# A change to a kernel

A Trainium2 kernel in raw Bass. Each change is traced through the code before it is run; then its result is given, and at the end why.

## The inputs

From the reference program:

~~~python
D_MODEL = 1024
BATCH = 1
SEQ = 512
DEPTH = 2
DEC_BATCH = 1
DEC_SEQ = 32
PAST_LEN = 1024
CHUNK = 64
N_EVEN = (DEPTH + 1) // 2
N_ODD = DEPTH // 2
EPS = 1e-6
A_CHUNK = 128
A_WIDTH = D_MODEL // 2
A_HEADS = 4
A_GROUP = A_WIDTH // A_HEADS
B_HEAD_DIM = 64
B_Q_HEADS = (D_MODEL // 2) // B_HEAD_DIM
B_KV_HEADS = 2
B_GROUPS = B_Q_HEADS // B_KV_HEADS
B_WINDOW = 128
B_WIN_CHUNKS = B_WINDOW // CHUNK
B_QW = B_Q_HEADS * B_HEAD_DIM
B_KW = B_KV_HEADS * B_HEAD_DIM
ROPE_DIMS = B_HEAD_DIM // 4
ROPE_THETA = 500000.0
AB_IN = 2 * A_WIDTH + B_QW + 2 * B_KW
AB_OUT = A_WIDTH + B_QW
C_WINDOWS = (2, 4, 8, 16)
C_GROUPS = len(C_WINDOWS)
C_GROUP = D_MODEL // C_GROUPS
C_HIST = max(C_WINDOWS) - 1
D_FF = -(-8 * D_MODEL // (3 * 256)) * 256
kernel_name = 'hybrid_streaming_encoder_step'
_drawn_inputs = setup_inputs
def setup_inputs(seed: int = 0) -> dict:
    key = jax.random.key(seed)
    ks = jax.random.split(key, 18)
    f32 = jnp.float32
    nrm = lambda k, shape, s: jax.random.normal(k, shape, f32) * s
    return {
        'x_prompt': nrm(ks[0], (BATCH, SEQ, D_MODEL), 1.0),
        'x_sample': nrm(ks[1], (DEC_BATCH, DEC_SEQ, D_MODEL), 1.0),
        'cache_b_k': nrm(ks[2], (N_EVEN, DEC_BATCH, B_WINDOW, B_KV_HEADS, B_HEAD_DIM), 1.0),
        'cache_b_v': nrm(ks[3], (N_EVEN, DEC_BATCH, B_WINDOW, B_KV_HEADS, B_HEAD_DIM), 1.0),
        'state_c_pool': nrm(ks[4], (N_ODD, DEC_BATCH, C_HIST, D_MODEL), 1.0),
        'norm_g': 1.0 + nrm(ks[5], (DEPTH, 4, D_MODEL), 0.05),
        'ab_w_in': nrm(ks[6], (N_EVEN, D_MODEL, AB_IN), D_MODEL ** -0.5),
        'a_ln_g': 1.0 + nrm(ks[7], (N_EVEN, A_WIDTH), 0.05),
        'a_ln_b': nrm(ks[8], (N_EVEN, A_WIDTH), 0.02),
        'a_ws': nrm(ks[9], (N_EVEN, A_HEADS, A_CHUNK, A_CHUNK), A_CHUNK ** -0.5),
        'a_bs': 1.0 + nrm(ks[10], (N_EVEN, A_HEADS, A_CHUNK), 0.05),
        'b_sinks': nrm(ks[11], (N_EVEN, B_Q_HEADS), 0.5),
        'ab_w_out': nrm(ks[12], (N_EVEN, AB_OUT, D_MODEL), AB_OUT ** -0.5),
        'c_w': nrm(ks[13], (N_ODD, C_GROUPS, C_GROUP, C_GROUP), C_GROUP ** -0.5),
        'c_scale': 1.0 + nrm(ks[14], (N_ODD, D_MODEL), 0.05),
        'ffn_w_in': nrm(ks[15], (DEPTH, D_MODEL, 2 * D_FF), D_MODEL ** -0.5),
        'ffn_w_out': nrm(ks[16], (DEPTH, D_FF, D_MODEL), D_FF ** -0.5),
    }
def setup_inputs(seed=0):
    import zlib
    import numpy as np
    out = dict(_drawn_inputs(seed))
    spreads = {}
    factors = {'a_ln_b': 2.956, 'b_sinks': 8.0}
    for name, (base, spread) in spreads.items():
        noise = np.random.default_rng([zlib.crc32(name.encode()), seed]).standard_normal(out[name].shape)
        drawn = base * np.exp(spread * noise) if base else spread * noise
        out[name] = __import__('jax').numpy.asarray(drawn.astype(out[name].dtype))
    for name, factor in factors.items():
        out[name] = (out[name] * factor).astype(out[name].dtype)
    return out
~~~

## The kernel

This version passes the check below. Parts that the changes do not touch are left out, as marked.

~~~python
from contextlib import ExitStack
import concourse.bass as bass
import numpy as np
from concourse import mybir
F32 = mybir.dt.float32
F32R = mybir.dt.float32r
ACT = mybir.ActivationFunctionType
ALU = mybir.AluOpType
AX = mybir.AxisListType
P = 128
D = 1024
KC = D // P
SEQ, DEC, PAST = 512, 32, 1024
TOK = SEQ + DEC
# ... lines 15 to 17 left out
CHUNK = 64
NCH = SEQ // CHUNK
HD = 64
AW = 512
AH = 4
NQ, NKV = 8, 2
# ... lines 24 to 29 left out
SCALE = HD ** -0.5
TILES = [(t * P, P) for t in range(SEQ // P)] + [(SEQ, DEC)]
NT = len(TILES)
EXT = HIST + SEQ + HIST + DEC
EXP, EXS = HIST, 2 * HIST + SEQ
# ... lines 35 to 42 stand in the diff
U_FO = (U_FI[0] + 2 * FC, U_FI[1] + 2 * FC)
U_C = U_FO[0] + 4 * KC
U_END = U_FO[1] + 4 * KC
NRAW, NSPLIT = 2, 4
# ... lines 47 to 54 left out
def unit_dmas(m):
    if U_IN + 6 <= m < U_IN + 10:
# ... lines 57 to 73 left out
def build(nc, x_prompt, x_sample, cache_k, cache_v, state, norm_g, ab_w_in, ln_g, ln_b, a_ws, a_bs, b_sinks,
          ab_w_out, c_w, c_scale, ffn_w_in, ffn_w_out, constants,
          y_p, y_s, bk_p, bv_p, cp_p, bk_s, bv_s, cp_s, av_s):
    with ExitStack() as ctx:
        def sb(name, shape, dt=F32, scope=ctx):
            return scope.enter_context(nc.sbuf_tensor(name, shape, dt))
        def sem(name):
            return ctx.enter_context(nc.semaphore(name))
        ps = ctx.enter_context(nc.psum_tensor("ps", [P, 8 * 512], F32))
        def flat(b, c0, n, p=P):
            return ps[0:p, b * 512 + c0:b * 512 + c0 + n]
        def pair(b):
            return ps[:, b * 512:(b + 2) * 512].rearrange("p (b n) -> p b n", b=2)[:, :, 0:HALF]
        def halves(ap):
            return ap.rearrange("p (b n) -> p b n", b=2)
        h = sb("h", [P, KC, TOK])
        xhi = sb("xhi", [P, KC, TOK], F32R)
        with ExitStack() as used:
            xlo = sb("xlo", [P, KC, TOK], F32R, used)
# ... lines 93 to 97 left out
        r_pre = sb("r_pre", [P, TOK])
        acc_post = sb("acc_post", [P, TOK])
        acc_pre = sb("acc_pre", [P, TOK])
        tmp = sb("tmp", [P, 2, TOK])
        tmp2 = sb("tmp2", [P, 2, TOK])
        ident = sb("ident", [P, P])
# ... lines 104 to 106 left out
        rstd = sb("rstd", [P, NT])
# ... lines 108 to 110 left out
        def gain(layer, j, k):
            c = (layer * 4 + j) * KC + k
            return gains[:, c:c + 1]
        def scale_c(k):
            return gains[:, 64 + k:65 + k]
        with ExitStack() as ab:
# ... lines 117 to 119 left out
            u_raw = ab_sb("u_raw", [P, AH, TOK])
            gated = ab_sb("gated", [P, AH, TOK])
            va = ab_sb("va", [P, NT, AW])
            ln_gb = ab_sb("ln_gb", [P, 2, AW])
            bs_b = ab_sb("bs_b", [P, AH, P])
            cossin = ab_sb("cossin", [P, 2, TOK])
            q_r = ab_sb("q_r", [P, 4 * TOK])
            k_r = ab_sb("k_r", [P, TOK])
            v_t = ab_sb("v_t", [P, 4, P])
            v_even = ab_sb("v_even", [P, 4, P])
            v_s = ab_sb("v_s", [P, P])
            k_s = ab_sb("k_s", [P, P])
            wm_t = ab_sb("wm_t", [P, AH, P])
# ... lines 133 to 149 left out
        with ExitStack() as first:
            x_tok = sb("x_tok", [P, NT, D], F32, first)
            gain_rows = sb("gain_rows", [72, P], F32, first)
            ws = sb("ws", [P, AH, P], F32, first)
            k_cache = sb("k_cache", [CHUNK, P], F32, first)
# ... lines 155 to 168 left out
        w_loaded = [sem(f"w_loaded{i}") for i in range(NRAW)]
        w_hi, w_lo, w_used = sem("w_hi"), sem("w_lo"), sem("w_used")
        x_loaded = [sem(f"x_loaded{i}") for i in range(NT)]
        ident_loaded, gains_loaded, rope_loaded = sem("ident_loaded"), sem("gains_loaded"), sem("rope_loaded")
        ws_loaded, bs_loaded, ln_loaded = sem("ws_loaded"), sem("bs_loaded"), sem("ln_loaded")
        sinks_loaded, kc_loaded, vc_loaded = sem("sinks_loaded"), sem("kc_loaded"), sem("vc_loaded")
        hist_loaded, inverse_loaded = sem("hist_loaded"), sem("inverse_loaded")
        set_up, set_sample, set_stats, set_gaps = sem("set_up"), sem("set_sample"), sem("set_stats"), sem("set_gaps")
        gains_turned, gains_ready = sem("gains_turned"), sem("gains_ready")
        x_turned, h_first, x_squared = sem("x_turned"), sem("h_first"), sem("x_squared")
        ws_turned, wm_ready, kc_turned, kc_ready = sem("ws_turned"), sem("wm_ready"), sem("kc_turned"), sem("kc_ready")
        sum_ready, rms_ready, rstd_ready = sem("sum_ready"), sem("rms_ready"), sem("rstd_ready")
        rstd_spread, r_ready = sem("rstd_spread"), sem("r_ready")
        z_evacuated, acc_zeroed, acc_added = sem("z_evacuated"), sem("acc_zeroed"), sem("acc_added")
        z_scaled, h_added, h_squared, pre_added = sem("z_scaled"), sem("h_added"), sem("h_squared"), sem("pre_added")
        normed, x_hi, x_lo = sem("normed"), sem("x_hi"), sem("x_lo")
        va_gelu, va_stats, va_bn, ln_rms_ready = sem("va_gelu"), sem("va_stats"), sem("va_bn"), sem("ln_rms_ready")
        ln_rstd_ready, va_normed, va_scaled, va_ready = sem("ln_rstd_ready"), sem("va_normed"), sem("va_scaled"), sem("va_ready")
        v_evacuated, rope_swapped, rope_sined, rope_cosined = sem("v_evacuated"), sem("rope_swapped"), sem("rope_sined"), sem("rope_cosined")
        rope_done, k_s_ready, k_turned, k_out_ready = sem("rope_done"), sem("k_s_ready"), sem("k_turned"), sem("k_out_ready")
        gate_done, gate_biased, sinks_ready = sem("gate_done"), sem("gate_biased"), sem("sinks_ready")
        scored, s_masked, topped, peaked = sem("scored"), sem("s_masked"), sem("topped"), sem("peaked")
        shifted, sink_shifted, exp_done, summed = sem("shifted"), sem("sink_shifted"), sem("exp_done"), sem("summed")
# ... lines 192 to 197 stand in the diff
        dif_early, dif_ready, win_read = sem("dif_early"), sem("dif_ready"), sem("win_read")
        pool_first = sem("pool_first")
        y_turned, y_ready_act, y_ready_dve = sem("y_turned"), sem("y_ready_act"), sem("y_ready_dve")
        y_stored, out_stored = sem("y_stored"), sem("out_stored")
# ... lines 202 to 286 left out
        def _(pe):
# ... lines 288 to 303 left out
            def spread(n):
                pe.wait_ge(rstd_ready, n + 1)
                for t, (t0, w) in enumerate(TILES):
                    if n == 0:
                        lhs, rhs = rstd[0:w, t:t + 1].broadcast_to([w, P]), ident[0:w, 0:w]
                    else:
                        lhs, rhs = rstd[:, t:t + 1].broadcast_to([P, P]), ident[:, P - w:P]
                    mm = pe.matmul(flat(6, P + t0, w), lhs, rhs, start=True, stop=True)
                mm.then_inc(rstd_spread, 1)
            pe.wait_ge(ident_loaded, 16)
            pe.wait_ge(gains_loaded, 32)
            pe.transpose(flat(7, 0, 72), gain_rows[:, :], ident[0:72, 0:72]).then_inc(gains_turned, 1)
            for k in range(KC):
                if k >= 4:
                    pe.wait_ge(h_first, k - 3)
                if k == 3:
                    pe.wait_ge(gains_ready, 1)
                for t, (t0, n) in enumerate(TILES):
                    if k == 0:
# ... lines 323 to 339 stand in the diff
                pe.wait_ge(w_lo, m + 1)
                pe.wait_ge(x_lo, 2 * j + 2)
                for t, (t0, n) in enumerate(TILES):
                    for c in range(2):
                        k = 2 * j + c
                        mm = product(flat(t, 0, AW, n), xhi[:, k, t0:t0 + n], xlo[:, k, t0:t0 + n],
# ... lines 346 to 351 stand in the diff
            for t, (t0, n) in enumerate(TILES):
                if t == NT - 1:
                    pe.wait_ge(va_gelu, NT)
                out = flat(5, t * P, P) if t < NT - 1 else flat(4, 0, P, n)
                for k in range(KC):
                    mm = product(out, xhi[:, k, t0:t0 + n], xlo[:, k, t0:t0 + n],
                                 whi[:, s, k * P:(k + 1) * P], wlo[:, s, k * P:(k + 1) * P], k == 0, k == KC - 1)
            mm.then_inc(w_used, 1)
# ... lines 360 to 367 stand in the diff
                    mm = both_halves(bank, m, k, xhi, xlo, k, k == 0, k == KC - 1)
                mm.then_inc(w_used, 1)
            pe.wait_ge(va_ready, NT)
            for a in range(AH):
# ... lines 372 to 376 left out
                for t, (t0, n) in enumerate(TILES):
                    mm = pe.matmul(flat(bank, t0, n), va[0:n, t, a * P:(a + 1) * P], wm_t[0:n, a, 0:n],
# ... lines 379 to 383 left out
            pe.transpose(flat(5, P, P, DEC), k_r[:, SEQ:TOK], ident[:, :]).then_inc(k_turned, 1)
            def scores(c):
# ... lines 386 to 393 left out
                if c == NCH:
                    pe.wait_ge(k_s_ready, 1)
                    pe.wait_ge(kc_ready, 1)
# ... lines 397 to 399 left out
                else:
                    for g in range(NKV):
                        r = slice(g * HD, (g + 1) * HD)
                        for j in range(2):
# ... lines 404 to 411 left out
                            if c:
                                mm = pe.matmul(flat(bank + g, col + CHUNK, CHUNK), lhs, k_r[r, (c - 1) * CHUNK:c * CHUNK],
                                               start=True, stop=True)
                mm.then_inc(scored, 1)
            def turn_probs(c):
# ... lines 417 to 421 left out
                w = CHUNK if c == 0 else P
                for j in range(2 if c == NCH else 4):
                    mm = pe.transpose(flat(6, j * P, P, w), s_sb[:, c % 2, j * P:j * P + w], ident[:, :])
                mm.then_inc(p_turned, 1)
            def weigh_values(c):
                pe.wait_ge(p_t_ready, c + 1)
# ... lines 428 to 434 stand in the diff
                w = CHUNK if c == 0 else P
                for g in range(NKV):
                    cols = slice(g * HD, (g + 1) * HD)
                    v = v_s[:, cols] if c == NCH else v_t[:, c // 2, cols] if c % 2 else v_even[0:w, c // 2, cols]
# ... lines 439 to 442 left out
            def u_step(n):
                t, k = divmod(n, KC)
                m = U_IN + 10 + t
                if k == 0:
# ... lines 447 to 449 left out
                    else:
                        pe.wait_ge(u_evacuated, t)
                mm = both_halves(0, m, k, xhi, xlo, k, k == 0, k == KC - 1)
                if k == KC - 1:
                    mm.then_inc(w_used, 1)
# ... lines 455 to 463 left out
            def mixer_out(m, j, i, first):
# ... lines 465 to 471 left out
                mm.then_inc(w_used, 1)
# ... lines 473 to 477 left out
            def ffn_layer(layer, n_post):
                base = U_FI[layer]
                xb = 8 * (2 * layer + 1)
                for k in range(KC):
                    pe.wait_ge(x_lo, xb + k + 1)
                    for j in range(3):
# ... lines 484 to 486 left out
                        if k == KC - 1:
                            mm.then_inc(w_used, 1)
# ... lines 489 to 492 left out
                pe.wait_ge(r_ready, n_post + 2)
                for k in range(KC):
                    mm = both_halves(6, base + 3, k, xhi, xlo, k, k == 0, k == KC - 1)
                mm.then_inc(w_used, 1)
                with pe.Fori(1, FC // 2) as i:
                    for j in range(4):
# ... lines 499 to 503 left out
                        mm.then_inc(w_used, 1)
                pe.wait_ge(gu_scaled, FC * (layer + 1))
                base = U_FO[layer]
                with pe.Fori(0, KC // 2) as i:
                    for d in range(2):
                        pe.wait_ge(z_evacuated, i * 2 + (8 * (2 * layer + 1) + d - 1))
                        for j, (a, b) in enumerate(PIECES):
# ... lines 511 to 515 left out
                            mm.then_inc(w_used, 1)
# ... lines 517 to 535 left out
            for e in range(2 * len(GROUPS)):
# ... lines 537 to 540 left out
                if o == 0:
                    pe.wait_ge(w_lo, m + 1)
                    pe.wait_ge(x_lo, 16 + 2 * (j + 1))
# ... lines 544 to 556 left out
                if o:
                    mm.then_inc(w_used, 1)
# ... lines 559 to 564 left out
            for k in range(KC):
                pe.wait_ge(h_added, 24 + k + 1)
                if k == 0:
                    pe.wait_ge(r_ready, 8)
# ... lines 569 to 577 left out
        def _(act):
            def hi_part(m, i=0, step=0):
                if step:
                    act.wait_ge(w_loaded[m % NRAW], i * (16 * step // NRAW) + loaded(m))
                    act.wait_ge(w_used, i * step + (m - NSPLIT + 1))
                else:
                    act.wait_ge(w_loaded[m % NRAW], loaded(m))
                    if m >= NSPLIT:
                        act.wait_ge(w_used, m - NSPLIT + 1)
                n = unit_columns(m)
                act.activation(whi[:, m % NSPLIT, 0:n], raw[:, m % NRAW, 0:n], ACT.Copy).then_inc(w_hi, 1)
            def root(n):
# ... lines 590 to 595 left out
                act.activation(rms[:, :], src, ACT.Sqrt, scale=1.0 / D, bias=eps[:, :]).then_inc(rms_ready, 1)
            def keep_spread(n, dst):
                act.wait_ge(rstd_spread, n + 1)
                act.activation(dst[:, :], flat(6, P, TOK), ACT.Copy).then_inc(r_ready, 1)
            def warm(func):
                act.activation(warmed[:, :], eps[:, :], func)
            act.dma_start(ident[:, :], constants[:, 0:P]).then_inc(ident_loaded, 16)
            act.dma_start(gain_rows[0:64, :], norm_g.rearrange("l j (k p) -> (l j k) p", p=P)).then_inc(gains_loaded, 16)
            act.dma_start(gain_rows[64:72, :], c_scale[0].rearrange("(k p) -> k p", p=P)).then_inc(gains_loaded, 16)
            act.dma_start(ws[:, :, :], a_ws[0].rearrange("h i j -> i h j")).then_inc(ws_loaded, 16)
            act.dma_start(k_cache[:, :], cache_k[0, 0, WIN - CHUNK:WIN].rearrange("t g d -> t (g d)")).then_inc(kc_loaded, 16)
            act.dma_start(v_s[CHUNK:P, :], cache_v[0, 0, WIN - CHUNK:WIN].rearrange("t g d -> t (g d)")).then_inc(vc_loaded, 16)
            act.dma_start(cossin[:, :, :], constants[:, P:P + 2 * TOK].rearrange("p (a n) -> p a n", a=2)).then_inc(rope_loaded, 16)
            act.dma_start(ln_gb[:, 0, :], ln_g[0].partition_broadcast(P)).then_inc(ln_loaded, 16)
            act.dma_start(ln_gb[:, 1, :], ln_b[0].partition_broadcast(P)).then_inc(ln_loaded, 16)
            act.dma_start(bs_b[:, :, :].rearrange("p h i -> p (h i)"),
                          a_bs[0].rearrange("h i -> (h i)").partition_broadcast(P)).then_inc(bs_loaded, 16)
            act.dma_start(sinks[:, :], b_sinks[0].partition_broadcast(P)).then_inc(sinks_loaded, 16)
# ... lines 614 to 649 stand in the diff
            act.activation(k_out[:, 0, :], flat(5, 0, P), ACT.Copy)
            act.activation(k_out[0:DEC, 1, :], flat(5, P, P, DEC), ACT.Copy).then_inc(k_out_ready, 1)
            def exps(c):
                w = CHUNK if c == 0 else P
# ... lines 654 to 658 left out
            def keep_turned(c):
# ... lines 660 to 662 left out
                w = CHUNK if c == 0 else P
                n = (2 if c == NCH else 4) * P
                act.activation(p_t[0:w, 0:n], flat(6, 0, n, w), ACT.Copy).then_inc(p_t_ready, 1)
            def attended(c):
                n = DEC if c == NCH else CHUNK
                return slice(c * CHUNK, c * CHUNK + n), flat(7, 0, 4 * n).rearrange("p (t q) -> p t q", t=4)
            def attended_hi(c):
# ... lines 670 to 701 stand in the diff
                act.activation(yhi[:, t, :], gated[:, t, :], ACT.Copy).then_inc(ya_hi, 1)
            def evacuate_z(s, n, chunk, i, step, bank, used, scale=1.0):
                act.wait_ge(w_used, i * (4 * step) + used) if step else act.wait_ge(w_used, used)
                act.activation(halves(z[:, bass.ds(i * step + chunk, 1), :].rearrange("p o n -> p (o n)"))
                               if step else halves(z[:, chunk, :]), pair(bank), ACT.Copy, scale=scale)
                if step:
                    act.wait_ge(acc_added, i * step + (8 * s + n - 1))
                elif 8 * s + n >= 2:
                    act.wait_ge(acc_added, 8 * s + n - 1)
                act.activation(halves(tmp2[:, n % 2, :]), pair(bank), ACT.Square, scale=scale).then_inc(z_evacuated, 1)
            for d in range(KC):
                evacuate_z(0, d, d, 0, 0, OUT_BANKS[d % 4], U_OUT + d + 1)
                if d < KC - 1:
                    hi_part(U_OUT + 4 + d)
            def residual(s, split, late):
# ... lines 717 to 719 left out
                for k in range(KC):
                    act.wait_ge(h_added, 8 * s + k + 1)
                    if split is not None:
                        act.activation(xhi[:, k, :], h[:, k, :], ACT.Copy, scale=split(k)).then_inc(x_hi, 1)
# ... lines 724 to 731 left out
            def ffn_layer(layer, n_post):
# ... lines 733 to 737 left out
                def tiles_pair(i, following, i2, step2):
                    for f in range(2):
                        act.wait_ge(gu_scaled, i * 2 + (FC * layer + f + 1))
                        act.activation(tmp2[:, 0, :], tmp[:, 0, :], ACT.Silu).then_inc(silu_done, 1)
                        hi_part(following + 2 * f, i2, step2)
                        act.wait_ge(m_ready, i * 2 + (FC * layer + f + 1))
                        act.activation(mhi[:, bass.ds(i * 2 + f, 1), :].rearrange("p o n -> p (o n)"), tmp2[:, 1, :],
                                       ACT.Copy).then_inc(m_hi, 1)
# ... lines 746 to 764 left out
                def evacuate_z_loop(s, d, i, bank, used):
                    act.wait_ge(w_used, i * 8 + used)
                    act.activation(halves(z[:, bass.ds(i * 2 + d, 1), :].rearrange("p o n -> p (o n)")), pair(bank), ACT.Copy)
                    act.wait_ge(acc_added, i * 2 + (8 * s + d - 1))
                    act.activation(halves(tmp2[:, d, :]), pair(bank), ACT.Square).then_inc(z_evacuated, 1)
# ... lines 770 to 772 left out
            residual(0, lambda k: gain(0, 2, k), U_OUT + 11)
            ffn_layer(0, 1)
            residual(1, None, U_C + 3)
            act.wait_ge(hist_turned, 1)
            act.activation(ext[:, :, EXS - HIST:EXS], flat(0, 0, P).rearrange("p (k n) -> p k n", k=KC)[:, :, 0:HIST],
                           ACT.Copy).then_inc(hist_ready, 1)
# ... lines 779 to 785 stand in the diff
            act.wait_ge(ext_turned, 1)
            act.activation(pool_out[:, 0, :], flat(2, 0, D, HIST), ACT.Copy)
            act.activation(pool_out[:, 1, :], flat(4, 0, D, HIST), ACT.Copy).then_inc(pool_out_ready, 1)
            for j, g in enumerate(GROUPS):
                act.wait_ge(dif_ready, j + 1)
                act.activation(xhi[:, 2 * g:2 * g + 2, :], dif[:, j % 2, :, :], ACT.Copy).then_inc(x_hi, 2)
            for e in range(2 * len(GROUPS)):
                j, o = divmod(e, 2)
                c = 2 * GROUPS[j] + o
# ... lines 795 to 797 left out
                else:
                    act.wait_ge(w_used, U_C + j + 1)
                act.activation(halves(z_pool[:, c, :]), pair(bank), ACT.Copy, scale=scale_c(c))
                act.wait_ge(acc_added, 16 + e - 1)
                act.activation(halves(tmp2[:, e % 2, :]), pair(bank), ACT.Square, scale=scale_c(c)).then_inc(z_evacuated, 1)
# ... lines 803 to 808 left out
            keep_spread(7, r_post)
            for t, (t0, n) in enumerate(TILES):
                if t % 2 == 0:
                    act.wait_ge(y_turned, t + 1)
                    act.activation(y_tok[0:n, t, :], flat(0 if t == NT - 1 else 2 * t, 0, D, n), ACT.Copy)\
                        .then_inc(y_ready_act, 1)
        @block.vector
        def _(dve):
            def lo_part(m, i=0, step=0):
                dve.wait_ge(w_hi, i * step + (m + 1) if step else m + 1)
                s, n = m % NSPLIT, unit_columns(m)
                dve.tensor_tensor(wlo[:, s, 0:n], raw[:, m % NRAW, 0:n], whi[:, s, 0:n].bitcast(F32), ALU.subtract)\
                    .then_inc(w_lo, 1)
            def invert(n):
                dve.wait_ge(rms_ready, n + 1)
# ... lines 824 to 854 stand in the diff
            dve.tensor_copy(sink_p[CHUNK:P, :], sinks[CHUNK:P, 1:NQ:2])
            for a in range(4):
                op = dve.tensor_copy(sink_s[a * DEC:(a + 1) * DEC, :], sinks[a * DEC:(a + 1) * DEC, a:NQ:4])
            op.then_inc(sinks_ready, 1)
            for t, (t0, n) in enumerate(TILES):
                dve.wait_ge(va_gelu, t + 1)
                dve.bn_stats(stats[0:n, t, :], va[0:n, t, :]).then_inc(va_stats, 1)
            dve.wait_ge(set_stats, 1)
# ... lines 863 to 870 stand in the diff
            for t, (t0, n) in enumerate(TILES):
                dve.tensor_scalar(va[0:n, t, :], va[0:n, t, :], mean_var[0:n, t, 0:1], ln_rstd[0:n, t:t + 1],
                                  ALU.subtract, ALU.mult).then_inc(va_normed, 1)
            lo_part(7)
            half = ROPE // 2
            swap = [*range(half, ROPE), *range(half), *range(ROPE, 32)]
            def rope_parts(r):
                dve.wait_ge(w_used, U_IN + 6 + r)
                if r >= 2:
                    dve.wait_ge(rope_done, r - 1)
                elif r == 0:
                    dve.wait_ge(x_lo, KC)
                src = pair((6, 0, 2, 4, 6)[r])
                dve.stream_shuffle(halves(tmp[:, r % 2, :]), src, swap).then_inc(rope_swapped, 1)
                dve.tensor_tensor(halves(tmp2[:, r % 2, :]), src, halves(cossin[:, 0, :]), ALU.mult).then_inc(rope_cosined, 1)
            def rope_sum(r):
                dve.wait_ge(rope_sined, r + 1)
                dve.wait_ge(rope_cosined, r + 1)
                a, b = tmp[:, r % 2, :], tmp2[:, r % 2, :]
# ... lines 890 to 892 left out
                t = r - 1
                by_chunk = lambda ap: ap[:, 0:SEQ].rearrange("p (c q) -> p c q", c=NCH)
                dst = q_r[:, 0:4 * SEQ].rearrange("p (c t q) -> p c t q", c=NCH, t=4)[:, :, t, :]
                dve.tensor_tensor(dst, by_chunk(a), by_chunk(b), ALU.add)
# ... lines 897 to 903 stand in the diff
            def bias_gate(a):
                dve.wait_ge(gate_done, a + 1)
                bank = 2 * (a % 2)
                dve.tensor_tensor(gated[:, a, 0:SEQ].rearrange("p (n i) -> p n i", i=P),
                                  flat(bank, 0, SEQ).rearrange("p (n i) -> p n i", i=P),
                                  bs_b[:, a:a + 1, :].broadcast_to([P, SEQ // P, P]), ALU.add)
                dve.tensor_tensor(gated[:, a, SEQ:TOK], flat(bank, SEQ, DEC), bs_b[:, a, 0:DEC], ALU.add)\
                    .then_inc(gate_biased, 1)
            dve.wait_ge(bs_loaded, 16)
            for a in range(AH):
                bias_gate(a)
            lo_part(13)
            def shift(c):
                n, b = (2, c % 2) if c == NCH else (4, c % 2)
                w = CHUNK if c == 0 else P
# ... lines 919 to 923 left out
                scale = SCALE
# ... lines 925 to 927 left out
                if c == NCH:
                    for g in range(NKV):
                        dve.scalar_tensor_tensor(dst[:, g, :], srcs[g][:, 0, :], SCALE, mask_s[:, :],
                                                 ALU.mult, ALU.add).then_inc(s_masked, 1)
                    dve.wait_ge(s_masked, NKV)
                    srcs, scale = [dst[:, g:g + 1, :] for g in range(NKV)], 1.0
# ... lines 934 to 936 left out
                dve.scalar_tensor_tensor(peak[:, b, 0:n], top[:, b, 0:n], scale, sink, ALU.mult, ALU.max).then_inc(peaked, 1)
                dve.wait_ge(peaked, c + 1)
                for g in range(NKV):
                    part = slice(g * npg, (g + 1) * npg)
                    dve.scalar_tensor_tensor(dst[:, part, :], srcs[g], scale,
                                             peak[:, b, part].unsqueeze(2).broadcast_to([P, npg, w]),
                                             ALU.mult, ALU.subtract).then_inc(shifted, 1)
                dve.tensor_tensor(sunk[:, b, 0:n], sink, peak[:, b, 0:n], ALU.subtract).then_inc(sink_shifted, 1)
            def denominator(c):
                n, b = (2, c % 2) if c == NCH else (4, c % 2)
                w = CHUNK if c == 0 else P
# ... lines 948 to 953 left out
                dve.reciprocal(rden[:, b, 0:n], den2[:, b, 0:n]).then_inc(rden_ready, 1)
            def attended_lo(c):
                n = DEC if c == NCH else CHUNK
# ... lines 957 to 977 stand in the diff
                dve.tensor_tensor(ylo[:, t, :], gated[:, t, :], yhi[:, t, :].bitcast(F32), ALU.subtract).then_inc(ya_lo, 1)
            def add_squares(s, n, slot, i=0, step=0):
                if step:
# ... lines 981 to 988 left out
            for d in range(KC):
                if d < KC - 1:
                    lo_part(U_OUT + 4 + d)
                add_squares(0, d, d % 2)
            def residual(s, layer, post, split, late):
                invert(2 * s + 1)
                dve.wait_ge(r_ready, 2 * s + 2)
                def lo(k):
                    dve.wait_ge(x_hi, split[0] + k + 1)
                    dve.scalar_tensor_tensor(xlo[:, k, :], h[:, k, :], split[1](k), xhi[:, k, :].bitcast(F32),
                                             ALU.mult, ALU.subtract).then_inc(x_lo, 1)
                for k in range(KC):
                    if 8 * s + k >= 2:
                        dve.wait_ge(h_added, 8 * s + k - 1)
                    dve.tensor_tensor(tmp[:, k % 2, :], (z_pool if s == 2 else z)[:, k, :], r_post[:, :], ALU.mult).then_inc(z_scaled, 1)
# ... lines 1004 to 1006 left out
                    dve.scalar_tensor_tensor(h[:, k, :], tmp[:, k % 2, :], gain(layer, post, k), h[:, k, :],
                                             ALU.mult, ALU.add).then_inc(h_added, 1)
# ... lines 1009 to 1012 left out
            def ffn_layer(layer, n_post):
                invert(n_post + 1)
                dve.wait_ge(r_ready, n_post + 2)
# ... lines 1016 to 1018 left out
                def tiles_pair(i, following, i2, step2, looped):
                    for f in range(2):
# ... lines 1021 to 1023 left out
                        dve.wait_ge(w_used, i * 4 + (base + 2 * f + 2))
                        dve.wait_ge(m_lo, at(0))
                        dve.tensor_tensor(halves(tmp[:, 0, :]), gate, r, ALU.mult)
                        dve.tensor_tensor(halves(tmp[:, 1, :]), up, r, ALU.mult).then_inc(gu_scaled, 1)
                        lo_part(following + 2 * f, i2, step2)
                        dve.wait_ge(silu_done, at(1))
                        dve.tensor_tensor(tmp2[:, 1, :], tmp2[:, 0, :], tmp[:, 1, :], ALU.mult).then_inc(m_ready, 1)
# ... lines 1031 to 1053 left out
            residual(0, 0, 1, (8, lambda k: gain(0, 2, k)), U_OUT + 11)
# ... lines 1055 to 1057 left out
            dve.wait_ge(r_ready, 5)
            for n, k in enumerate(POOL_ORDER):
                if n >= 2:
                    dve.wait_ge(ext_ready, n - 1)
                normalise(n, k)
            windows_dve = 0
            dve.wait_ge(hist_ready, 1)
            dve.wait_ge(ext_zeroed, 1)
            dve.wait_ge(inverse_loaded, 16)
            pool_count = 0
# ... lines 1068 to 1080 stand in the diff
                        src, lead = dst, 2 * lead
                    dve.wait_ge(win_dve, windows_dve)
                    total = src
                else:
# ... lines 1085 to 1087 left out
                if j >= 2:
                    dve.wait_ge(x_hi, 16 + 2 * (j - 1))
                out = dif[:, j % 2, :, :]
                dve.tensor_tensor(early[:, :, :], total[:, :, EXP:EXP + 16],
                                  inverse[:, g:g + 1, :].broadcast_to([P, 2, 16]), ALU.mult).then_inc(dif_early, 1)
                dve.scalar_tensor_tensor(out[:, :, 16:SEQ], total[:, :, EXP + 16:EXP + SEQ], 1.0 / w,
                                         ext[:, pairs, EXP + 16:EXP + SEQ], ALU.mult, ALU.subtract)
                dve.scalar_tensor_tensor(out[:, :, SEQ:TOK], total[:, :, EXS:EXT], 1.0 / w,
                                         ext[:, pairs, EXS:EXT], ALU.mult, ALU.subtract).then_inc(win_read, 1)
                dve.wait_ge(dif_early, j + 1)
                dve.tensor_tensor(out[:, :, 0:16], early[:, :, :], ext[:, pairs, EXP:EXP + 16], ALU.subtract)\
                    .then_inc(dif_ready, 1)
                dve.wait_ge(x_hi, 16 + 2 * (j + 1))
                dve.wait_ge(dif_ready, j + 1)
                dve.tensor_tensor(xlo[:, pairs, :], out, xhi[:, pairs, :].bitcast(F32), ALU.subtract).then_inc(x_lo, 2)
# ... lines 1103 to 1114 left out
        def _(pool):
# ... lines 1116 to 1118 left out
            pool.memset(k_s[:, DEC:CHUNK], 0.0)
            pool.memset(mask_s[:, 0:DEC], 0.0)
            pool.memset(mask_s[:, CHUNK:P], 0.0)
            pool.memset(mask_s[:, DEC:CHUNK], MASKED).then_inc(set_sample, 1)
# ... lines 1123 to 1125 left out
            for t, (t0, n) in enumerate(TILES):
                pool.wait_ge(va_normed, t + 1)
                pool.tensor_tensor(va[0:n, t, :], va[0:n, t, :], ln_gb[0:n, 0, :], ALU.mult).then_inc(va_scaled, 1)
            for t, (t0, n) in enumerate(TILES):
                pool.wait_ge(va_scaled, t + 1)
# ... lines 1131 to 1139 stand in the diff
                if r == 1:
                    pool.wait_ge(rope_done, 1)
                    pool.tensor_copy(k_s[:, 0:DEC], k_r[:, SEQ:TOK]).then_inc(k_s_ready, 1)
            pool.wait_ge(k_out_ready, 1)
            pool.dma_start(bk_p[0, 0].rearrange("t g d -> t (g d)"), k_out[:, 0, :]).then_inc(out_stored, 16)
            pool.dma_start(bk_s[0, 0].rearrange("t g d -> t (g d)"), k_out[0:DEC, 1, :]).then_inc(out_stored, 16)
            for c in range(NCH + 1):
                n, b = (2, c % 2) if c == NCH else (4, c % 2)
                w = CHUNK if c == 0 else P
                p = s_sb[:, b, 0:n * P].rearrange("p (c s) -> p c s", c=n)[:, :, 0:w]
                pool.wait_ge(rden_ready, c + 1)
                pool.tensor_tensor(p, p, rden[:, b, 0:n].unsqueeze(2).broadcast_to([P, n, w]), ALU.mult).then_inc(p_ready, 1)
            for t in range(AH):
                pool.wait_ge(u_gelu, t + 1)
                pool.wait_ge(gate_biased, t + 1)
                pool.tensor_tensor(gated[:, t, :], gated[:, t, :], u_raw[:, t, :], ALU.mult).then_inc(ya_ready, 1)
# ... lines 1156 to 1167 left out
            pool.wait_ge(w_used, U_FO[0] + 4 * KC)
            pool.dma_start(hist[:, :], state[0, 0]).then_inc(hist_loaded, 16)
            pool.dma_start(inverse[:, :, :].rearrange("p g n -> p (g n)"), constants[:, P + 2 * TOK:]).then_inc(inverse_loaded, 16)
            pool.memset(ext[:, :, 0:HIST], 0.0).then_inc(ext_zeroed, 1)
            zero_sum(3)
            add_squares(1)
# ... lines 1174 to 1188 stand in the diff
                    src, lead = dst, 2 * lead
            pool.wait_ge(pool_out_ready, 1)
            pool.dma_start(cp_p[0, 0], pool_out[:, 0, :]).then_inc(out_stored, 16)
            pool.dma_start(cp_s[0, 0], pool_out[:, 1, :]).then_inc(out_stored, 16)
# ... lines 1193 to 1197 left out
_OUTS = [(1, SEQ, D), (1, DEC, D), (1, 1, WIN, NKV, HD), (1, 1, WIN, NKV, HD), (1, 1, HIST, D),
         (1, 1, DEC, NKV, HD), (1, 1, DEC, NKV, HD), (1, 1, HIST, D), (1, 1, DEC, AH, P)]
# ... lines 1200 to 1215 left out
~~~

## The check

Each version is built for the chip and then run in the instruction-level simulator with its race detector on. The run must end, and the outputs must be finite and agree with the reference within bounds. A version can fail by a data race, a semaphore race, a deadlock, NaN or inf, wrong values, a read of memory that it has not written, or a refusal by the build. The simulator fills memory that was never written with NaN and refuses most reads of bytes that still belong to an earlier tile.

## Change 1, to the kernel above

~~~diff
--- before.py
+++ after.py
@@ -35,8 +35,8 @@
 PIECES = ((0, 6), (6, 12), (12, 17), (17, 22))
 MIXER_STORES = (5, 7)
 OUT_BANKS = (2, 4, 6, 0)
-GROUPS = (1, 0, 2, 3)
-POOL_ORDER = (4, 5, 6, 7, 2, 3, 0, 1)
+GROUPS = (1, 0, 3, 2)
+POOL_ORDER = (4, 5, 2, 3, 0, 1, 6, 7)
 U_IN = 0
 U_OUT = U_IN + 14
 U_FI = (U_OUT + 8, U_OUT + 8 + 2 * FC + 4 * KC + 4)
@@ -192,6 +192,7 @@
         den_ready, rden_ready, p_ready = sem("den_ready"), sem("rden_ready"), sem("p_ready")
         p_turned, p_t_ready, pv_done, att_hi, att_lo = sem("p_turned"), sem("p_t_ready"), sem("pv_done"), sem("att_hi"), sem("att_lo")
         u_evacuated, u_gelu, ya_ready, ya_hi, ya_lo = sem("u_evacuated"), sem("u_gelu"), sem("ya_ready"), sem("ya_hi"), sem("ya_lo")
+        v_ready, rope_scaled = sem("v_ready"), sem("rope_scaled")
         gu_scaled, silu_done, m_ready, m_hi, m_lo = sem("gu_scaled"), sem("silu_done"), sem("m_ready"), sem("m_hi"), sem("m_lo")
         ext_zeroed, hist_turned, hist_ready, ext_ready = sem("ext_zeroed"), sem("hist_turned"), sem("hist_ready"), sem("ext_ready")
         ext_turned, pool_out_ready, win_dve, win_pool = sem("ext_turned"), sem("pool_out_ready"), sem("win_dve"), sem("win_pool")
@@ -323,17 +324,7 @@
                         pe.wait_ge(x_loaded[t], 16)
                     mm = pe.transpose(flat(2 * (k % 4), t0, n), x_tok[0:n, t, k * P:(k + 1) * P], ident[0:n, 0:n])
                 mm.then_inc(x_turned, 1)
-            pe.wait_ge(ws_loaded, 16)
-            pe.wait_ge(h_first, 5)
-            for a in range(AH):
-                mm = pe.transpose(flat(0, a * P, P), ws[:, a, :], ident[:, :])
-            mm.then_inc(ws_turned, 1)
-            pe.wait_ge(kc_loaded, 16)
-            pe.transpose(flat(1, 0, CHUNK), k_cache[:, :], ident[0:CHUNK, 0:CHUNK]).then_inc(kc_turned, 1)
-            pe.wait_ge(h_first, KC)
-            spread(0)
-            pe.wait_ge(wm_ready, 1)
-            pe.wait_ge(kc_ready, 1)
+            pe.wait_ge(h_first, 7)
             for j in range(4):
                 m = U_IN + j
                 s = m % NSPLIT
@@ -346,6 +337,8 @@
                                      whi[:, s, c * AW:(c + 1) * AW], wlo[:, s, c * AW:(c + 1) * AW],
                                      k == 0, k == KC - 1)
                 mm.then_inc(w_used, 1)
+            pe.wait_ge(h_first, KC)
+            spread(0)
             m = U_IN + 4
             s = m % NSPLIT
             pe.wait_ge(w_lo, m + 1)
@@ -360,8 +353,19 @@
             for r, bank in enumerate((6, 0, 2, 4, 6)):
                 m = U_IN + 5 + r
                 pe.wait_ge(w_lo, m + 1)
+                if r == 0:
+                    pe.wait_ge(r_ready, 1)
+                if r == 2:
+                    pe.wait_ge(v_evacuated, 2)
+                    pe.wait_ge(ws_loaded, 16)
+                    for a in range(AH):
+                        mm = pe.transpose(flat(4, a * P, P), ws[:, a, :], ident[:, :])
+                    mm.then_inc(ws_turned, 1)
+                    pe.wait_ge(kc_loaded, 16)
+                    pe.transpose(flat(5, 0, CHUNK), k_cache[:, :], ident[0:CHUNK, 0:CHUNK]).then_inc(kc_turned, 1)
                 if r == 3:
-                    pe.wait_ge(v_evacuated, 4)
+                    pe.wait_ge(wm_ready, 1)
+                    pe.wait_ge(kc_ready, 1)
                 if r == 4:
                     pe.wait_ge(rope_cosined, 1)
                 for k in range(KC):
@@ -428,7 +432,8 @@
                 if c >= 1:
                     pe.wait_ge(att_lo, c)
                 if c == 0:
-                    pe.wait_ge(v_evacuated, 4)
+                    pe.wait_ge(v_ready, 2)
+                    pe.wait_ge(v_evacuated, 2)
                 if c == NCH:
                     pe.wait_ge(vc_loaded, 16)
                     pe.wait_ge(set_gaps, 1)
@@ -614,36 +619,35 @@
             act.wait_ge(set_up, 1)
             act.wait_ge(gains_turned, 1)
             act.activation(gains[:, :], flat(7, 0, 72), ACT.Copy).then_inc(gains_ready, 1)
+            act.wait_ge(gains_ready, 1)
+            for k in range(KC):
+                if k in (2, 5):
+                    hi_part(k // 3)
+                act.wait_ge(h_first, k + 1)
+                act.activation(xhi[:, k, :], h[:, k, :], ACT.Copy, scale=gain(0, 0, k)).then_inc(x_hi, 1)
             for t, (t0, n) in enumerate(TILES):
                 act.wait_ge(x_loaded[t], 16)
                 if t:
                     act.wait_ge(x_squared, t)
                 act.activation(u_raw[0:n, 0:2, 0:512], x_tok[0:n, t, :].rearrange("p (a b) -> p a b", a=2), ACT.Square,
                                accum_out=ssq[0:n, t:t + 1]).then_inc(x_squared, 1)
+                if t in (0, 3):
+                    hi_part(2 + t // 3)
             root(0)
-            hi_part(0)
-            keep_spread(0, r_pre)
-            def hi_of_normed(phase, k, g):
-                act.wait_ge(normed, k + 1)
-                act.activation(xhi[:, k, :], tmp[:, k % 2, :], ACT.Copy, scale=g).then_inc(x_hi, 1)
-            for k in range(KC):
-                hi_of_normed(0, k, gain(0, 0, k))
-                if k in (0, 3, 5):
-                    hi_part((1, None, None, 2, None, 3)[k])
             hi_part(4)
+            act.wait_ge(rstd_ready, 1)
             act.wait_ge(w_used, 4)
             for t, (t0, n) in enumerate(TILES):
-                act.activation(va[0:n, t, :], flat(t, 0, AW, n), ACT.Gelu_apprx_tanh).then_inc(va_gelu, 1)
+                act.activation(va[0:n, t, :], flat(t, 0, AW, n), ACT.Gelu_apprx_tanh, scale=rstd[0:n, t:t + 1])\
+                    .then_inc(va_gelu, 1)
+            keep_spread(0, r_pre)
             for m in (5, 6, 7):
                 hi_part(m)
             act.wait_ge(va_bn, NT)
             act.activation(ln_rms[:, :], mean_var[:, :, 1], ACT.Sqrt, bias=eps[:, :]).then_inc(ln_rms_ready, 1)
-            act.wait_ge(w_used, 5)
-            bank5 = flat(5, 0, 512).rearrange("p (j n) -> p j n", j=4)
-            act.activation(v_t[:, :, :], bank5, ACT.Copy).then_inc(v_evacuated, 1)
-            act.activation(v_even[0:CHUNK, :, :], bank5[0:CHUNK], ACT.Copy).then_inc(v_evacuated, 1)
-            act.activation(v_even[CHUNK:P, 1:4, :], bank5[CHUNK:P, 0:3, :], ACT.Copy).then_inc(v_evacuated, 1)
-            act.activation(v_s[0:DEC, :], flat(4, 0, P, DEC), ACT.Copy).then_inc(v_evacuated, 1)
+            act.wait_ge(v_evacuated, 1)
+            act.activation(v_even[0:CHUNK, :, :], v_t[0:CHUNK, :, :], ACT.Copy).then_inc(v_ready, 1)
+            act.activation(v_even[CHUNK:P, 1:4, :], v_t[CHUNK:P, 0:3, :], ACT.Copy).then_inc(v_ready, 1)
             for m in range(8, 14):
                 hi_part(m)
             act.wait_ge(k_turned, 1)
@@ -670,32 +674,25 @@
                 act.wait_ge(pv_done, c + 1)
                 cols, src = attended(c)
                 act.activation(yhi[:, 4:8, cols], src, ACT.Copy).then_inc(att_hi, 1)
-            def evacuate_u(t, func):
-                act.wait_ge(w_used, U_IN + 11 + t)
-                mm = act.activation(halves(u_raw[:, t, :]), pair(0), func)
-                mm.then_inc(u_evacuated, 1)
             for i in range(NCH + 3):
                 if i <= NCH:
                     exps(i)
                 if i == 2:
-                    evacuate_u(0, ACT.Copy)
                     hi_part(14)
                 if i == 5:
-                    evacuate_u(1, ACT.Copy)
                     hi_part(15)
                 if i == 7:
-                    evacuate_u(2, ACT.Copy)
                     hi_part(16)
                 if 1 <= i <= NCH + 1:
                     keep_turned(i - 1)
                 if i >= 2:
                     attended_hi(i - 2)
                 if i == NCH + 1:
-                    act.wait_ge(u_evacuated, 3)
                     for t in range(3):
+                        act.wait_ge(u_evacuated, t + 1)
                         act.activation(u_raw[:, t, :], u_raw[:, t, :], ACT.Gelu_apprx_tanh).then_inc(u_gelu, 1)
-            act.wait_ge(w_used, U_IN + 14)
-            act.activation(halves(u_raw[:, 3, :]), pair(0), ACT.Gelu_apprx_tanh).then_inc(u_gelu, 1)
+            act.wait_ge(u_evacuated, 4)
+            act.activation(u_raw[:, 3, :], u_raw[:, 3, :], ACT.Gelu_apprx_tanh).then_inc(u_gelu, 1)
             hi_part(17)
             for t in range(AH):
                 act.wait_ge(ya_ready, t + 1)
@@ -779,7 +776,7 @@
             root(4)
             keep_spread(4, r_pre)
             for n, k in enumerate(POOL_ORDER):
-                act.wait_ge(normed, KC + n + 1)
+                act.wait_ge(normed, n + 1)
                 g = gain(1, 0, k)
                 act.activation(ext[:, k, EXP:EXP + SEQ], tmp[:, n % 2, 0:SEQ], ACT.Copy, scale=g)
                 act.activation(ext[:, k, EXS:EXT], tmp[:, n % 2, SEQ:TOK], ACT.Copy, scale=g).then_inc(ext_ready, 1)
@@ -824,31 +821,21 @@
                 dve.reciprocal(rstd[:, :], rms[:, :]).then_inc(rstd_ready, 1)
             dve.memset(wm_t[CHUNK:P, :, 0:CHUNK], 0.0)
             dve.memset(v_s[DEC:CHUNK, :], 0.0).then_inc(set_gaps, 1)
-            for k in range(KC):
-                dve.wait_ge(x_turned, k + 1)
-                dve.tensor_copy(h[:, k, :], flat(2 * (k % 4), 0, TOK)).then_inc(h_first, 1)
+            for k in range(KC + 1):
+                if k < KC:
+                    dve.wait_ge(x_turned, k + 1)
+                    dve.tensor_copy(h[:, k, :], flat(2 * (k % 4), 0, TOK)).then_inc(h_first, 1)
+                if k >= 1:
+                    dve.wait_ge(x_hi, k)
+                    dve.scalar_tensor_tensor(xlo[:, k - 1, :], h[:, k - 1, :], gain(0, 0, k - 1),
+                                             xhi[:, k - 1, :].bitcast(F32), ALU.mult, ALU.subtract).then_inc(x_lo, 1)
+                if k in (2, 5):
+                    lo_part(k // 3)
+            lo_part(2)
+            lo_part(3)
             invert(0)
-            lo_part(0)
-            dve.wait_ge(ws_turned, 1)
-            turned = flat(0, 0, 512).rearrange("p (h i) -> p h i", h=AH)
-            dve.tensor_copy(wm_t[0:CHUNK, :, :], turned[0:CHUNK])
-            dve.tensor_copy(wm_t[CHUNK:P, :, CHUNK:P], turned[CHUNK:P, :, CHUNK:P]).then_inc(wm_ready, 1)
-            dve.wait_ge(kc_turned, 1)
-            dve.tensor_copy(k_s[:, CHUNK:P], flat(1, 0, CHUNK)).then_inc(kc_ready, 1)
             def normalise(n, k):
                 dve.tensor_tensor(tmp[:, n % 2, :], h[:, k, :], r_pre[:, :], ALU.mult).then_inc(normed, 1)
-            dve.wait_ge(r_ready, 1)
-            for k in range(KC + 1):
-                if k < KC:
-                    if k >= 2:
-                        dve.wait_ge(x_lo, k - 1)
-                    normalise(k, k)
-                if k >= 1:
-                    dve.wait_ge(x_hi, k)
-                    dve.scalar_tensor_tensor(xlo[:, k - 1, :], tmp[:, (k - 1) % 2, :], gain(0, 0, k - 1),
-                                             xhi[:, k - 1, :].bitcast(F32), ALU.mult, ALU.subtract).then_inc(x_lo, 1)
-                if k in (1, 4, 6):
-                    lo_part({1: 1, 4: 2, 6: 3}[k])
             lo_part(4)
             dve.wait_ge(sinks_loaded, 16)
             dve.tensor_copy(sink_p[0:CHUNK, :], sinks[0:CHUNK, 0:NQ:2])
@@ -863,8 +850,12 @@
             for t, (t0, n) in enumerate(TILES):
                 dve.wait_ge(va_stats, t + 1)
                 dve.bn_aggr(mean_var[0:n, t, :], stats[0:n, t, :]).then_inc(va_bn, 1)
-            for m in (5, 6):
-                lo_part(m)
+            lo_part(5)
+            dve.wait_ge(w_used, 5)
+            dve.tensor_tensor(v_t[:, :, :], flat(5, 0, 512).rearrange("p (j n) -> p j n", j=4),
+                              rstd[:, 0:4].unsqueeze(2).broadcast_to([P, 4, P]), ALU.mult).then_inc(v_evacuated, 1)
+            dve.tensor_scalar(v_s[0:DEC, :], flat(4, 0, P, DEC), rstd[0:DEC, 4:5], None, ALU.mult).then_inc(v_evacuated, 1)
+            lo_part(6)
             dve.wait_ge(ln_rms_ready, 1)
             dve.reciprocal(ln_rstd[:, :], ln_rms[:, :]).then_inc(ln_rstd_ready, 1)
             dve.wait_ge(ln_rstd_ready, 1)
@@ -897,7 +888,18 @@
                 dve.tensor_tensor(q_r[:, 4 * SEQ + t * DEC:4 * SEQ + (t + 1) * DEC], a[:, SEQ:TOK], b[:, SEQ:TOK],
                                   ALU.add).then_inc(rope_done, 1)
             dve.wait_ge(rope_loaded, 16)
+            dve.wait_ge(r_ready, 1)
+            for a in range(2):
+                dve.tensor_tensor(cossin[:, a, :], cossin[:, a, :], r_pre[:, :], ALU.mult).then_inc(rope_scaled, 1)
+            dve.wait_ge(rope_scaled, 2)
             for r in range(5):
+                if r == 2:
+                    dve.wait_ge(ws_turned, 1)
+                    turned = flat(4, 0, 512).rearrange("p (h i) -> p h i", h=AH)
+                    dve.tensor_copy(wm_t[0:CHUNK, :, :], turned[0:CHUNK])
+                    dve.tensor_copy(wm_t[CHUNK:P, :, CHUNK:P], turned[CHUNK:P, :, CHUNK:P]).then_inc(wm_ready, 1)
+                    dve.wait_ge(kc_turned, 1)
+                    dve.tensor_copy(k_s[:, CHUNK:P], flat(5, 0, CHUNK)).then_inc(kc_ready, 1)
                 rope_parts(r)
                 lo_part(8 + r)
                 rope_sum(r)
@@ -957,21 +959,23 @@
                 cols, src = slice(c * CHUNK, c * CHUNK + n), flat(7, 0, 4 * n).rearrange("p (t q) -> p t q", t=4)
                 dve.wait_ge(att_hi, c + 1)
                 dve.tensor_tensor(ylo[:, 4:8, cols], src, yhi[:, 4:8, cols].bitcast(F32), ALU.subtract).then_inc(att_lo, 1)
+            def evacuate_u(t):
+                dve.wait_ge(w_used, U_IN + 11 + t)
+                dve.tensor_tensor(halves(u_raw[:, t, :]), pair(0), halves(r_pre[:, :]), ALU.mult).then_inc(u_evacuated, 1)
             dve.wait_ge(sinks_ready, 1)
             dve.wait_ge(set_sample, 1)
             for i in range(NCH + 3):
                 if i <= NCH:
                     shift(i)
-                if i == 2:
-                    lo_part(14)
-                if i == 5:
-                    lo_part(15)
-                if i == 7:
-                    lo_part(16)
+                if i in (2, 5, 7):
+                    t = (2, 5, 7).index(i)
+                    evacuate_u(t)
+                    lo_part(14 + t)
                 if i <= NCH:
                     denominator(i)
                 if i >= 2:
                     attended_lo(i - 2)
+            evacuate_u(3)
             lo_part(17)
             for t in range(AH):
                 dve.wait_ge(ya_hi, t + 1)
@@ -1068,13 +1072,16 @@
             for j, g in enumerate(GROUPS):
                 w = POOLS[g]
                 pairs = slice(2 * g, 2 * g + 2)
-                if g < 2:
+                if g != 2:
                     dve.wait_ge(ext_ready, max(POOL_ORDER.index(2 * g), POOL_ORDER.index(2 * g + 1)) + 1)
                     src, lead = ext[:, pairs, :], 1
                     for level in range(g + 1):
                         dst = win[0][level % 2][:, :, :]
                         if level:
                             dve.wait_ge(win_dve, windows_dve)
+                        elif j:
+                            dve.wait_ge(win_read, j)
+                            dve.wait_ge(dif_early, j)
                         dve.tensor_tensor(dst[:, :, 2 * lead - 1:EXT], src[:, :, 2 * lead - 1:EXT],
                                           src[:, :, lead - 1:EXT - lead], ALU.add).then_inc(win_dve, 1)
                         windows_dve += 1
@@ -1131,9 +1138,10 @@
                 pool.tensor_tensor(va[0:n, t, :], va[0:n, t, :], ln_gb[0:n, 1, :], ALU.add).then_inc(va_ready, 1)
             pool.wait_ge(va_ready, NT)
             pool.dma_start(av_s[0, 0].rearrange("t h c -> t (h c)"), va[0:DEC, NT - 1, :]).then_inc(out_stored, 16)
-            pool.wait_ge(v_evacuated, 4)
+            pool.wait_ge(v_evacuated, 2)
             pool.dma_start(bv_p[0, 0].rearrange("t g d -> t (g d)"), v_t[:, 3, :]).then_inc(out_stored, 16)
             pool.dma_start(bv_s[0, 0].rearrange("t g d -> t (g d)"), v_s[0:DEC, :]).then_inc(out_stored, 16)
+            pool.wait_ge(rope_scaled, 2)
             for r in range(5):
                 pool.wait_ge(rope_swapped, r + 1)
                 pool.tensor_tensor(tmp[:, r % 2, :], tmp[:, r % 2, :], cossin[:, 1, :], ALU.mult).then_inc(rope_sined, 1)
@@ -1174,15 +1182,13 @@
             done = 0
             pool.wait_ge(hist_ready, 1)
             pool.wait_ge(ext_zeroed, 1)
-            for g in (2, 3):
+            for g in (2,):
                 pool.wait_ge(ext_ready, max(POOL_ORDER.index(2 * g), POOL_ORDER.index(2 * g + 1)) + 1)
                 src, lead = ext[:, 2 * g:2 * g + 2, :], 1
                 for level in range(g + 1):
                     dst = win[1][level % 2][:, :, :]
                     if level:
                         pool.wait_ge(win_pool, done)
-                    if g == 3 and level == 0:
-                        pool.wait_ge(win_read, GROUPS.index(2) + 1)
                     pool.tensor_tensor(dst[:, :, 2 * lead - 1:EXT], src[:, :, 2 * lead - 1:EXT],
                                        src[:, :, lead - 1:EXT - lead], ALU.add).then_inc(win_pool, 1)
                     done += 1
~~~

### Trace

1. Hunks in order.
 - GROUPS and POOL_ORDER are reordered.
 - New semaphores `v_ready` and `rope_scaled`.
 - PE: the ws and k_cache transposes move from before the first matmuls to r == 2, into banks 4 and 5. `spread(0)` moves after the j loop. New waits on `h_first` 7, `r_ready` 1 and `v_evacuated` 2.
 - PE: `weigh_values(0)` waits for `v_ready` 2 and `v_evacuated` 2.
 - ACT: xhi is made from h before the norm is known, squares come later, `va` takes `scale=rstd`, v_even is copied from v_t, and u evacuation leaves ACT.
 - ACT: the `normed` wait drops its KC offset.
 - DVE: xlo from h, v_t and v_s scaled by rstd, cossin scaled by r_pre, wm_t and k_s copies at r == 2, and `evacuate_u`.
 - DVE takes pool group 3; Pool keeps group 2 only and waits for `rope_scaled`.

2. Is the algebra intact? rstd is one number per token, so it commutes with the projection. The products now use h*g. `va` gets `scale=rstd[0:n, t:t + 1]`, token on partition. v_t gets `rstd[:, 0:4]` broadcast over 128 columns of bank 5, where tile j sits at columns j*128. v_s uses column 4. q and k get it through both halves of cossin, and u through `halves(r_pre[:, :])`. All five consumers are covered.

3. Can the start-up interleave deadlock? DVE at k=2 does h[2], waits x_hi 2, writes xlo[1], then `lo_part(0)` needs w_hi 1. ACT gives x_hi 1 and 2 from k=0 and 1, and runs `hi_part(0)` before its wait for h_first 3. At k=5 ACT runs `hi_part(1)` before h_first 6, and DVE needs x_hi 5 and w_hi 2, both already issued. At k=8 DVE needs x_hi 8. `lo_part(2)` and `lo_part(3)` need the hi parts at t=0 and t=3. `invert(0)` follows `root(0)`, which needs only ACT's squares. ACT's `hi_part(4)` needs w_used 1, which PE gives after w_lo 1 and x_lo 2. No cycle.

4. Are h and gains ordered for the new readers? xhi[k] waits h_first k+1. xlo[k-1] waits x_hi k, which ACT raised after seeing h_first k, so the h write had completed. ACT waits `gains_ready` 1 on its own write; DVE inherits that through x_hi. Closed by the x_hi chain.

5. Are the PSUM banks free when the j loop starts? x transposes use pairs 0, 2, 4 and 6; k=4,5,6 are the last users of banks 0 to 5. `h_first` 7 means h[6] has been copied, so `flat(t, 0, AW, n)` in banks 0 to 4 is free, and the late k=7 read touches only 6 and 7. Bank 5 for m=4 is covered too. `spread(0)` fills bank 6 from column 128 into bank 7, after h_first 8. Rope r=0 uses 6 and 7 and waits r_ready 1, raised by `keep_spread(0, r_pre)`. That is the line which replaces the old early order.

6. Do the moved transposes hit live data? At r=2 PE waits `v_evacuated` 2, so v in bank 5 and the sample v in bank 4 are read; va in bank 4 was covered by `va_gelu` NT. The ws transposes fill 4*128 = 512 columns, exactly bank 4; the cache takes 64 columns of bank 5. The r=2 product goes to banks 2 and 3 while DVE reads 4 and 5. The r=3 product overwrites 4 and 5 after `wm_ready` and `kc_ready`. DVE raises both at its own r=2, needing only ws_turned and kc_turned, which PE issues before the r=2 product. PE's r=2 needs w_lo 8 from `lo_part(7)`, issued before the loop; r=3 needs w_lo 9 from DVE's r=0. No circular wait.

7. Does the v path cycle? DVE waits w_used 5 after `lo_part(5)`. PE's m=4 needs w_lo 5, `va_gelu` 5 and the rstd spread, all earlier. ACT's `hi_part(7)` needs raw slot 1 freed, which `lo_part(5)` does, before the blocking wait. ACT then waits va_bn, already issued, and v_evacuated 1 before the v_even copies. `v_ready` 2 guards both copies for PE and `v_evacuated` 2 guards v_s. rstd on DVE is ordered for v_t, since va_gelu from ACT came after ACT's `rstd_ready` wait.

8. Is cossin raced? DVE waits rope_loaded 16 and r_ready 1, scales both planes, then waits `rope_scaled` 2. Pool, which reads plane 1, waits the same count. tmp is no longer used by the first norm, so rope is its first user; no older reader remains.

9. u evacuation: DVE at i=2 waits w_used 11 after shift(2). ACT's `hi_part(14)` already waits w_used 14-4+1 = 11, and DVE's `lo_part(14)` needed it at the same place, so no new blocking is added. i=7 needs 13, equally matched by `hi_part(16)`. ACT's in-place gelu waits u_evacuated t+1, and 4 for the last. The old squares scratch in u_raw is ordered through rms_ready. Mixer bank 0 comes back at d=3, unit 17; `lo_part(17)` follows `evacuate_u(3)` on DVE. PE's scheduling of u_step is partly left out.

10. Pool windows: ext indices are 4→0, 5→1, 2→2, 3→3, 0→4, 1→5, 6→6, 7→7. Thresholds: g=1 at 4, g=0 at 6, g=3 at 8, Pool's g=2 at 2. DVE j=0 writes win[0][0] then [1] and totals in [1]. j=1 writes [0] after win_read 1. j=2, g=3: level 0 overwrites [0], which j=1 still reads; is that held? `dve.wait_ge(win_read, j)` and `dif_early` with j=2 hold it. Levels 1 to 3 wait `win_dve`, ending in [1] with valid data from column 15 = EXP. Pool's only group gives win_pool 3. The `else` branch is left out, but `pool_count` starts at 0 and is kept separately.

11. `normed`: the old phase contributed 8, now none, and the pool loop waits n+1, matching. x_hi and x_lo still total 8 from the first phase, so 16+2(j+1) later is unchanged.

12. Operand legality: the new DVE reads take one PSUM tensor each; the [P,1] rstd scale and None second scalar are ordinary forms. Longer lives of ws, k_cache and x_tok could meet buffers placed over the `first` scope; those allocations are left out, and the attention outputs in yhi and ylo are written only after wm_ready.

13. No fault follows from the printed lines. The riskiest new access is the ws transpose into bank 4 beside v and va, closed by `pe.wait_ge(v_evacuated, 2)` and `wm_ready` at r == 3. A clean run is forecast, with the unseen weight order for GROUPS and the overlays as the remaining doubt.

Verdict before the run: it passes the check (chance of passing: 82 in 100).

### Result

The version passed the check.

## Why change 1 passed

A near version deadlocked:

~~~text
DeadlockException: Deadlock detected!
simulate(): machine quiescent with 58 timeline(s) still parked — deadlock:
  core 0 I-2550: parked on SemWait { wait: SyncWait { sync_type: semaphore, id: 199, ant_name: Some("ext_ready"), wait_mode: sem_ge_imm, wait_value: Some(8), wait_reg: None }, receive_overhead_ns: 29 }
  core 0 I-4032: parked on SemWai
~~~

From that version to this one:

~~~diff
--- before.py
+++ after.py
@@ -777,5 +777,5 @@
             keep_spread(4, r_pre)
             for n, k in enumerate(POOL_ORDER):
-                act.wait_ge(normed, KC + n + 1)
+                act.wait_ge(normed, n + 1)
                 g = gain(1, 0, k)
                 act.activation(ext[:, k, EXP:EXP + SEQ], tmp[:, n % 2, 0:SEQ], ACT.Copy, scale=g)
~~~

The first norm no longer calls `normalise`, since `xhi` and `xlo` are now made from `h` directly. Each call does one `.then_inc(normed, 1)`, so the 8 increments that the original kernel had before the pool loop are gone. The pool loop's own 8 are all that the printed code gives. The line that keeps this right is `act.wait_ge(normed, n + 1)`, which asks for 1 to 8.

The near version differs only there: it kept `KC + n + 1`, so ACT's first trip waits for 9. DVE issues two `normalise` calls and at n = 2 stops on `dve.wait_ge(ext_ready, n - 1)`, value 1. ACT is the raiser of `ext_ready` in that same loop, so `normed` stays at 2 and `ext_ready` at 0. Even all eight calls could not reach 9.

The message shows a wait for `ext_ready` 8. DVE would already be parked at 1 and Pool at 2, so this is likely a waiter in left-out PE lines; the message names no engine. In the original kernel the first norm's 8 increments satisfied the offset.

The rule comes from the code: an absolute semaphore threshold must count the earlier increments that are still issued, and no others.

The trace in hindsight. The forecast was right. Step 11 decided it: "the old phase contributed 8, now none, and the pool loop waits n+1, matching". The recount agrees, and the near version's deadlock confirms it. Step 13 named the ws transpose into bank 4 as the riskiest access; that is closed too, by `pe.wait_ge(v_evacuated, 2)` before it and by `wm_ready` before bank 4 is reused. 

Step 9 left PE's `u_step` scheduling partly open, step 10 left the `else` branch of the pool loop, and step 12 rested on unprinted allocations over the `first` scope. The pass settles these doubts for the simulator only; a chip run is not run.

To carry over. When a change removes a phase that incremented a shared semaphore, recount every later wait on it that carries that phase's total as an offset, here `KC` in the wait on `normed`.
